# A change to a kernel

A Trainium2 kernel in raw Bass. Each change is traced through the code before it is run; then its result is given, and at the end why.

## The inputs

From the reference program:

~~~python
D_MODEL = 2048
BATCH = 1
SEQ = 256
DEPTH = 2
GRID_W = 64
CTX_LEN = 256
HD = 64
H_A = 8
D_A = H_A * HD
H_B = 12
HKV_B = 4
D_B = H_B * HD
KV_B = HKV_B * HD
H_C = 6
NOPE_C = 128
ROPE_DIM = 64
QK_C = NOPE_C + ROPE_DIM
V_C = 128
D_C = H_C * V_C
Q_LORA = 768
KV_LORA = 512
D_MIX = D_A + D_B + D_C
N_IN = 3 * D_A + D_B + 2 * KV_B + Q_LORA + KV_LORA + ROPE_DIM + D_MIX
NA_ROWS = 8
NA_COLS = 16
SW_WINDOW = 128
SW_BLOCK = 128
Q_BLOCK = 128
ROPE_BASE = 10000.0
ADA_SCALE = 0.5
EPS = 1e-6
NEG_INF = -1e30
DEPTH_2 = 1
N_META = 16
POOL_WIDTH = D_MODEL
POOL_WINDOWS = (2, 4, 8, 16)
N_POOL_GROUPS = len(POOL_WINDOWS)
POOL_GROUP = POOL_WIDTH // N_POOL_GROUPS
CONV_WIDTH = D_MODEL
CONV_K = 3
N_BRANCHES = 2
FFN_HIDDEN = ((8 * D_MODEL // 3 + 255) // 256) * 256
IN_PROJ_WIDTH = POOL_WIDTH + 3 * CONV_WIDTH + N_BRANCHES * D_MODEL
_drawn_inputs = setup_inputs
def setup_inputs(seed=0):
    out = dict(first_inputs(seed))
    for name, value in second_inputs(seed + 1).items():
        if name != "x":
            out[name + "_2"] = value
    return out
def setup_inputs(seed=0):
    import zlib
    import numpy as np
    out = dict(_drawn_inputs(seed))
    spreads = {}
    factors = {'norm_w': 8.0,
     'b_ada': 8.0,
     'qn_a': 8.0,
     'kn_a': 8.0,
     'rpb_a': 8.0,
     'qn_b': 8.0,
     'kn_b': 8.0,
     'sink_b': 8.0,
     'qa_norm': 8.0,
     'kva_norm': 8.0,
     'w_qb': 3.327,
     'qn_c': 8.0,
     'kn_c': 8.0,
     'norm_mix_g_2': 2.993,
     'b_gate_2': 8.0,
     'pool_scale_2': 47.021,
     'norm_ffn_g_2': 20.173,
     'norm_final_g_2': 7.772}
    for name, (base, spread) in spreads.items():
        noise = np.random.default_rng([zlib.crc32(name.encode()), seed]).standard_normal(out[name].shape)
        drawn = base * np.exp(spread * noise) if base else spread * noise
        out[name] = __import__('jax').numpy.asarray(drawn.astype(out[name].dtype))
    for name, factor in factors.items():
        out[name] = (out[name] * factor).astype(out[name].dtype)
    return out
~~~

## The kernel

This version passes the check below. Parts that the changes do not touch are left out, as marked.

~~~python
import concourse.bass as bass
import numpy as np
from concourse import mybir
F32 = mybir.dt.float32
F32R = mybir.dt.float32r
ALU = mybir.AluOpType
ACT = mybir.ActivationFunctionType
AXX = mybir.AxisListType.X
P = 128
D = 2048
DT = D // P
L = 256
# ... lines 13 to 22 left out
NS = L + HD
WEIGHTS_AT, ONE_AT, TWO_AT = 64, 64, 0
LATER = 192
PW = 520
FFN = 5632
FT = FFN // P
WINDOWS = (2, 4, 8, 16)
EPS = 1e-6
NEG = -1e30
BIG = 3e38
CH = 1024
RAW = 4
RAW_OPEN = 8
RING = 3
LEAD = 2
ADA_FIRST = 8
ADA_ORDER = [0, 4, 1, 5, 2, 6, 3, 7] + list(range(8, 24))
# ... lines 40 to 45 stand in the diff
T_QN = 22
UNITS = (("B", 0), ("B", 1), ("C", 0), ("B", 2), ("B", 3), ("C", 1), ("B", 4), ("B", 5), ("A", 0), ("C", 2), ("A", 1),
         ("A", 2), ("A", 3))
def rows_of(kind, tile):
    return {"A": [tile], "B": [4 + tile], "C": [10 + 2 * tile, 11 + 2 * tile]}[kind]
Y_ORDER = [y for unit in UNITS for y in rows_of(*unit)]
def table(fields):
    at, out = 0, {}
    for name, n in fields:
        out[name] = (at, at + n)
        at += n
    return out, at
CONST, NCONST = table([
    ("ident", P), ("fold", HD), ("band", 5 * P), ("cols", GRID_W), ("cos", 2 * HD), ("sin", 2 * HD), ("mean", 1), ("sum4", 2),
    ("eps", 1)])
PARAM, NPARAM = table([
    ("b_ada", 2 * 48), ("norm_w", 2 * DT), ("qn_a", 2), ("kn_a", 2), ("qn_b", 2), ("kn_b", 2),
# ... lines 63 to 69 left out
    def up(self, *keys):
        self.n += self.step
        for k in keys:
            self.table[k if isinstance(k, tuple) else (k,)] = self.n
        return self.sem, self.step
    def at(self, *key):
        return self.sem, self.table[key] if Sig.known else 0
# ... lines 77 to 79 left out
    def then_inc(self, sem, step):
        return self
    def wait_ge(self, sem, n):
        return self
    def emit(self, *args, **kwargs):
        return self
    matmul = transpose = activation = tensor_tensor = tensor_scalar = scalar_tensor_tensor = emit
    tensor_copy = tensor_reduce = tensor_tensor_reduce = reciprocal = memset = dma_start = emit
class Group:
    def __init__(self, kind, layer, index, kt, width, cols, n, x, pieces, source, ready=None):
        self.kind, self.layer, self.index, self.kt, self.width, self.cols = kind, layer, index, kt, width, cols
        self.n, self.x, self.pieces, self.source, self.ready = n, x, pieces, source, ready
        self.kpc = CH // width
        self.nch = -(-kt // self.kpc)
        self.base = self.before = self.after = self.id = None
        self.ending = self.nch - 2 if kind in OUT_KINDS and index == 3 else None
OUT_KINDS = ("wout", "wo", "down")
# ... lines 97 to 102 stand in the diff
    cq, ckv, kpe, z = 2816, 3584, 4096, 4160
    nq = L if l else 2 * L
    tq, tk = nq // P, 4
# ... lines 106 to 113 stand in the diff
                           ("kvb", cols_of(kb, 256) + cols_of(vb, 256), tk), ("qb", hb[:8], tq),
                           ("ka", cols_of(ka, 512), tk), ("qa", cols_of(qa, 512), tq),
                           ("va", cols_of(va, 512), tk)):
        first.append(Group(kind, l, 0, DT, 512, cols, P * tt, "h", tt + 2, "w_in", "h" if l and kind == "ckv" else None))
    if l:
        first.insert(0, first.pop(5))
    for i in range(3):
        c = [(h * QK_C + a, h * QK_C + a + HD) for h in (2 * i, 2 * i + 1) for a in range(0, QK_C, HD)]
        second.append(Group("wqb", l, i, 6, 384, c, nq, "cq", tq + 2, "w_qb", "cq" if i == 0 else None))
    for i in range(3):
        second.append(Group("wkvb", l, i, 4, 512, cols_of(512 * i, 512), 512, "ckv", tk + 2, "w_kvb",
                            "ckv" if i == 0 else None))
    for i in range(4):
        third.append(Group("wout", l, i, DT, 512, [(512 * i, 512 * i + 512)], nq, "y", 4, "w_out",
                           "y" if i == 0 else None))
    return first, second, third
def tail_groups():
# ... lines 131 to 133 left out
    for g in range(4):
        mix.append(Group("u", None, g, DT, 512, span(512 * g), L + WINDOWS[g], "hn", 4, "w_in_2", "hn_mix" if g == 0 else None))
    for j in range(4):
        mix.append(Group("gc", None, j, DT, 512, span(2 * D + 512 * j), L + 2, "hn", 1, "w_in_2"))
        if j == 0:
            for g in range(4):
                mix.append(Group("ya", None, g, 4, 512, [(0, 512)], L, "pooled", 1, "pool_w_2", "pooled"))
        mix.append(Group("v", None, j, DT, 512, span(3 * D + 512 * j), L + 2, "hn", 1, "w_in_2"))
        mix.append(Group("gb", None, j, DT, 512, span(D + 512 * j), L, "latent", 4, "w_in_2"))
    for j in range(4):
        mix.append(Group("ga", None, j, DT, 512, span(4 * D + 512 * j), L, "latent", 4, "w_in_2"))
        mix.append(Group("gbr", None, j, DT, 512, span(5 * D + 512 * j), L, "latent", 1, "w_in_2"))
        mix.append(Group("mix", None, j, DT, 512, span(512 * j), L, "conv", 4, "conv_out_w_2",
                         "conv" if j == 0 else None))
    for j in range(4):
        mix.append(Group("wo", None, j, DT, 512, span(512 * j), L, "mixed", 4, "w_o_2", "mixed" if j == 0 else None))
    for g in range(FT // 2):
        ffn.append(Group("ffn", None, g, DT, 512, [(256 * g, 256 * g + 256), (FFN + 256 * g, FFN + 256 * g + 256)], L,
                         "hn", 2, "w_gate_up_2", "hn_ffn" if g == 0 else None))
    for j in range(4):
        ffn.append(Group("down", None, j, FT, 512, span(512 * j), L, "ffn", 4, "w_down_2", "ffn" if j == 0 else None))
# ... lines 155 to 157 left out
        self.kind, self.tile = UNITS[unit]
        self.layer, self.s, self.unit, self.stream, self.qt = layer, s, unit, stream, qt
# ... lines 160 to 164 left out
def slots_of(l):
    streams = 1 if l else 2
    places = [(u, c, q) for u in range(len(UNITS)) for c in range(streams) for q in range(2)]
    return [Slot(l, s, u, c, q, streams) for s, (u, c, q) in enumerate(places)]
def gates_of(l):
    return [(u, h, y) for u, unit in enumerate(UNITS) for h, y in enumerate(rows_of(*unit))]
class Plan:
    def __init__(self):
        self.steps, self.splits, self.groups, self.loads = [], [], [], []
        self.pending, self.turn, self.owner = [], 0, {0: None, 4: None}
        self.queue, self.at, self.left = [], 0, {}
        self.homes, self.before, self.more = [], [], []
    def add(self, *step):
        self.steps.append(step)
    def take(self):
        g, c = self.queue[self.at]
        self.at += 1
        self.splits.append((g, c, len(self.loads)))
        self.loads.append((g, c))
# ... lines 184 to 189 left out
    def enqueue(self, groups):
        for g in groups:
            g.id, g.m0 = len(self.groups), len(self.queue)
            self.groups.append(g)
            self.queue += [(g, c) for c in range(g.nch)]
    def gemm(self, groups):
        for _ in self.chunks(groups):
            pass
    def chunks(self, groups, made_before=0):
        for g in groups:
            g.base = 4 * self.turn
            self.turn ^= 1
            g.before, self.owner[g.base] = self.owner[g.base], g
        for g, after in zip(groups, groups[1:] + [None]):
            g.after, g.starts = None, True
            done = 0
            waiting, self.pending = self.pending, []
            made = made_before if g is groups[0] else 0
            for c in range(g.nch):
                if g.ready in ("h", "hn_mix", "hn_ffn", "cq", "y"):
                    upto = min(g.kt, 2 * c + 4)
                    for k in range(made, upto):
                        self.add("make", g, k)
                    made = max(made, upto)
                if g.kind == "wqb" and (g.index == 1 or g.index == 2 and c == 0):
                    self.add("make_kv", g.layer, 3 * (g.index - 1) + c)
                opening = g.id == 0
# ... lines 217 to 223 stand in the diff
                elif not closing:
                    self.add("chunk", g, c)
                self.last_chunk = g, c
                if opening:
# ... lines 228 to 239 stand in the diff
    def place_loads(self):
        turn, last = list(range(RAW)), {}
        for n in range(len(self.loads)):
            for a, b, more in self.more:
                if n == a:
                    turn = turn + more
                if n == b:
                    turn = [h for h in turn if h not in more]
            home = turn.pop(0)
            turn.append(home)
            self.homes.append(home)
            self.before.append(last.get(home))
            last[home] = n
    def flush(self):
        for p in self.pending:
            self.add("evac", *p)
        self.pending = []
    def mod_queue(self, groups):
        self.mods = [(g, c) for g in groups for c in range(8)]
    def mod(self, n=1):
        for _ in range(n):
            if self.mods:
                g, c = self.mods.pop(0)
                self.add("mod", g, c, len(self.loads))
                self.loads.append(("mod", g, c))
    def ada(self, g, c):
        self.add("ada", g, c, len(self.loads))
        self.loads.append(("ada", g, c))
def make_plan():
    pl = Plan()
# ... lines 270 to 272 left out
    for first, second, third in layers:
        every += first + second + third
    every += mix + ffn
    pl.enqueue(every)
    pl.add("start")
    for k in range(DT):
        pl.add("square", "x", k)
    opening = layers[0][0]
    chunks = pl.chunks(opening, DT)
    for i in range(ADA_FIRST):
        for c in range(8):
            pl.ada(i, c)
            if c == 7:
                pl.add("ada_row", i)
            if i == 1 and c in (2, 6):
                pl.split()
            if i == 0 and c == 3:
# ... lines 290 to 302 stand in the diff
    pl.add("scale", 0, 3)
    for k in range(12, DT):
        pl.add("make", opening[0], k)
    pl.mod_queue(MOD_FIRST)
    pl.add("load_conditions", 0)
    for _ in chunks:
        g, c = pl.last_chunk
# ... lines 310 to 316 stand in the diff
            pl.add("scale", l, None)
            pl.seam("layer", l)
            pl.mod_queue(MOD_LAST)
            chunks = pl.chunks(first)
            next(chunks)
            next(chunks)
            pl.add("load_conditions", 2)
            for _ in chunks:
                g, c = pl.last_chunk
                if g is first[1] and c == 4:
                    pl.add("conditions", 2)
                if g.id > first[1].id and (c % 2 or g.kind in ("kvb", "ka")):
                    pl.mod()
            assert not pl.mods
        pl.add("rq", l)
        pl.gemm(second)
        pl.flush()
        pl.add("barrier", ("gemm", l))
        pl.left[l] = pl.owner
        pl.turn, pl.owner = 0, {0: None, 4: None}
        slots = slots_of(l)
        for s in range(len(slots)):
            pl.add("score", l, slots, s)
            pl.add("att", l, slots, s)
            if s >= len(slots) - 3:
                pl.add("make", third[0], s - len(slots) + 3)
# ... lines 343 to 350 left out
        for _ in chunks:
            g, c = pl.last_chunk
            if l == 0:
                if g.index == 0 and c == 6:
                    pl.add("conditions", 1)
                if g.index and (g.index < 3 or c < g.ending):
                    pl.mod(2 if g.index < 3 and c == 0 else 1)
# ... lines 358 to 368 left out
def build(nc, d):
    pl = make_plan()
# ... lines 371 to 377 left out
    a_ev, v_ev, p_ev, e_ev = sig("a_ev"), sig("v_ev"), sig("p_ev"), sig("e_ev")
# ... lines 379 to 386 left out
    z_out = [sig(f"z_out{m}", 16) for m in range(4)]
# ... lines 388 to 391 left out
    by_engine = {"PE": (used, tile_done, ada_used, e_ev, scored, turned, valued), "AC": (hi, a_ev, a_copied, exped),
                 "VE": (lo, v_ev, maxed, normed, v_copied, y_made), "PO": (p_ev, second_normed)}
    place = [(nc.sbuf_base + 63) // 64 * 64]
    def region(nbytes):
        at = place[0]
# ... lines 397 to 399 left out
    def sb(name, shape, dt, at):
        return nc.alloc_sbuf_tensor_at("sb_" + name, list(shape), dt, offset=at)
# ... lines 402 to 437 left out
    SC = sb("scr", [P, 12, 512], F32, s_at)
# ... lines 439 to 467 left out
    PS = nc.alloc_psum_tensor("ps", [P, 8, 512], F32)
# ... lines 469 to 475 left out
    def two(v, stride):
        return bass.AP(v.tensor, v.offset, [list(v.ap[0]), [stride, 2], [1, 256]])
# ... lines 478 to 531 left out
    arow = SC[:, 11, :]
# ... lines 533 to 536 left out
    def conditions_of(i, t):
        a, b = (SC[:, 8 * t:8 * t + 4, :] if i == 1 else T[:, T_QA + 4 * t:T_QA + 4 * t + 4, :]), "p a b -> p (a b)"
# ... lines 539 to 553 left out
    def made_of(t):
        return SC[:, 2 + t if t < 3 else 7, :], SC[:, 5 + t % 2, 256 * (t // 2):256 * (t // 2) + 256]
# ... lines 556 to 558 left out
    def squares_of(tag):
        if tag == "x":
            return SC[:, 5, :], [SC[:, 6, :], SC[:, 7, :]], 512, 5, DT
        if tag == 0:
            return SC[:, 5, :], [SC[:, 6, :], SC[:, 7, :]], 512, 3, DT - 4
# ... lines 564 to 572 left out
    def token_tiles(n):
        return [(t, a, min(P, n - a)) for t, a in enumerate(range(0, n, P))]
    def read_of(n):
# ... lines 576 to 578 left out
        if what[0] == "mod":
            return v_ev.at("mod", what[1], what[2])
        return lo.at(what[0].id, what[1])
    def sync_engine(SP):
# ... lines 583 to 585 left out
        for n, what in enumerate(pl.loads):
            h = pl.homes[n]
            if pl.before[n] is not None:
                SP.wait_ge(*read_of(pl.before[n]))
            width = CH
            if what[0] not in ("ada", "mod"):
                g, c = what
                width = min(g.kpc, g.kt - c * g.kpc) * g.width
            SP.dma_start(raw_of(n)[:, 0:width], d["stream"][n][:, 0:width]).then_inc(*raw_in[h].up(n))
# ... lines 595 to 599 left out
    def tensor_engine(PE):
# ... lines 601 to 618 left out
        def mean(tag, buf, first, last, *keys):
            n, bank = squares_of(tag)[2:4]
            for t, a, w in token_tiles(n):
                mm = PE.matmul(PS[0:w, bank, t:t + 1], buf[:, a:a + w], C("mean"), start=first and t == 0, stop=last,
# ... lines 623 to 636 left out
            elif g.ready == "ckv":
                PE.wait_ge(*v_ev.at("ckv_lo", g.layer, k))
            elif g.ready == "y":
                PE.wait_ge(*v_ev.at("y_lo", g.layer, k))
            elif g.ready in ("hn_mix", "hn_ffn"):
                PE.wait_ge(*v_ev.at(g.ready, k))
            elif g.ready == "pooled":
                PE.wait_ge(*v_ev.at("pooled", 4 * g.index + k))
            elif g.ready in ("conv", "mixed"):
                PE.wait_ge(*v_ev.at(g.ready, k))
            elif g.ready == "ffn":
                PE.wait_ge(*v_ev.at("ffn", k))
        def banks_left(g):
            for e in drains[g.kind]:
                PE.wait_ge(*{"a": a_ev, "v": v_ev, "p": p_ev}[e].at("free", g.id))
        def banks_free(g):
            if g.before is not None:
# ... lines 654 to 660 stand in the diff
            PE.wait_ge(*lo.at(g.id, c))
            if c == 0 and g.starts:
                banks_free(g)
            if c == 0 and g.kind == "wout" and g.index < 2:
                attention_left(g.layer, g.index)
            ks = range(c * g.kpc, min(g.kt, (c + 1) * g.kpc))
            for j, k in enumerate(ks):
                ready(g, k)
                if k == g.kt - 1 and g.after is not None:
                    banks_free(g.after)
                w0 = j * g.width
                xh, xl = parts(g, k)
                if g.kind in X_KINDS:
                    wh, wl = whi[:, s, w0:w0 + g.width], wlo[:, s, w0:w0 + g.width]
                    for t in range(g.n // P):
                        o = PS[:, g.base + t, 0:g.width]
                        xt = slice(P * t, P * t + P)
                        PE.matmul(o, xh[:, xt], wh, start=k == 0, stop=False)
# ... lines 679 to 685 stand in the diff
                            PE.matmul(o, whi[:, s, w], xh, start=k == 0, stop=False)
                            mm = PE.matmul(o, whi[:, s, w], xl, start=False, stop=k == g.kt - 1)
                            continue
                        PE.matmul(o, whi[:, s, w], xh, start=k == 0, stop=False)
                        PE.matmul(o, whi[:, s, w], xl, start=False, stop=False)
                        mm = PE.matmul(o, wlo[:, s, w], xh, start=False, stop=k == g.kt - 1)
            mm.then_inc(*used.up((g.id, c), *([("done", g.id)] if c == g.nch - 1 else [])))
        def ending(g):
            for c in (g.ending, g.ending + 1):
                PE.wait_ge(*lo.at(g.id, c))
            for t in range(4):
                o = PS[:, g.base + t, 0:g.n]
                for c in (g.ending, g.ending + 1):
                    s = (g.m0 + c) % RING
                    for j, k in enumerate(range(c * g.kpc, (c + 1) * g.kpc)):
                        xh, xl = parts(g, k)
                        w = slice(j * g.width + t * P, j * g.width + t * P + P)
# ... lines 703 to 705 left out
                    if t == 3:
                        mm.then_inc(*used.up((g.id, c), *([("done", g.id)] if c > g.ending else [])))
                if t < 3:
                    mm.then_inc(*tile_done.up((g.id, t)))
        def evac(g, p):
            l = g.layer
            if g.kind == "kpe":
                if p == 0:
                    PE.wait_ge(*a_ev.at("kpt", l))
                    for t in range(4):
                        mm = PE.matmul(PS[:, g.base, t * P:t * P + HD], SC[:, 7, t * P:(t + 1) * P], C("fold"), start=True,
                                       stop=True)
                    mm.then_inc(*e_ev.up(("kpt", l)))
            elif g.kind in X_KINDS and g.kind != "va":
# ... lines 720 to 722 left out
                q, r = made_of(t) if g.kind in LATENT else (SC[:, 2 + t % 3, :], SC[:, 5 + t % 2, :])
# ... lines 724 to 728 left out
                b = g.base + t
# ... lines 730 to 738 left out
            elif g.kind in ("wout", "wo", "down"):
# ... lines 740 to 742 left out
                if k == DT - 2:
                    PE.wait_ge(*v_ev.at("sq", tag, DT - 3))
                    PE.wait_ge(*v_ev.at("free", before_last(g).id))
# ... lines 746 to 749 left out
        def before_last(g):
            return pl.groups[g.id - 1]
# ... lines 752 to 785 left out
        def values(l, slots, s):
# ... lines 787 to 790 left out
            if prior is not None:
                PE.wait_ge(*y_made.at(l, *prior))
            kts = (2, 3) if t.stream else (0, 1, 2, 3)
            if t.kind == "C":
                for h in range(2):
                    a = P * (2 * t.tile + h)
                    for i, kt in enumerate(kts):
                        mm = PE.matmul(PS[:, O_BANK, 256 * h:256 * h + 256], VC[:, kt, a:a + P], pt_of(t, h)[:, i, :],
                                       start=i == 0, stop=i == len(kts) - 1)
            else:
                v, a = (VA, P * t.tile) if t.kind == "A" else (VB, P * (t.tile // 3))
                for i, kt in enumerate(kts):
# ... lines 803 to 819 left out
        for st in pl.steps:
# ... lines 821 to 826 left out
            elif st[0] == "ending":
                ending(st[1])
# ... lines 829 to 838 left out
            elif st[0] == "layer":
                rstd_rows("x" if st[1] == 0 else 0)
                if st[1]:
                    PE.wait_ge(*v_ev.at("rstd", 0))
            elif st[0] in ("tail", "ffn"):
                tag = 1 if st[0] == "tail" else "wo"
                rstd_rows(tag)
                PE.wait_ge(*v_ev.at("rstd", tag))
            elif st[0] == "final":
                rstd_rows("down")
            elif st[0] == "barrier":
                barrier(None, "PE", st[1])
    O_BANK = 6
    def o_prior(t):
        if t.stream:
            return (t.unit, 0) if t.kind == "C" else None
        return (t.unit - 1, 0 if t.layer else 1) if t.unit else None
    def barrier(eng, name, at):
        for s in by_engine[name]:
            s.table["bar", at] = s.n
        for other, sigs in by_engine.items():
            if other != name and eng is not None:
                for s in sigs:
# ... lines 862 to 869 stand in the diff
            g, c, n = pl.splits[m]
            s = m % RING
            width = min(g.kpc, g.kt - c * g.kpc) * g.width
            AC.wait_ge(*raw_in[pl.homes[n]].at(n))
            if m >= RING:
                was = pl.splits[m - RING]
                AC.wait_ge(*used.at(was[0].id, was[1]))
            AC.activation(whi[:, s, 0:width], raw_of(n)[:, 0:width], ACT.Copy).then_inc(*hi.up((g.id, c)))
        def ada_row(g):
            AC.wait_ge(*ada_used.at(g, 7))
            if g:
                AC.wait_ge(*e_ev.at("ada", g - 1))
            AC.activation(arow, PS[:, ada_bank(g), :], ACT.Copy).then_inc(*a_ev.up(("arow", g)))
        def square(tag, k):
            acc, bufs, n, _, npool = squares_of(tag)
            src = square_source(tag, k)
            if tag == "x":
# ... lines 887 to 909 left out
            ins.then_inc(*a_ev.up(("root", tag)))
        def make_h(l, k):
            i = k % 2
            AC.wait_ge(*v_ev.at("xs", l, k))
            if k >= 2:
                AC.wait_ge(*v_ev.at("h", l, k - 2))
            for t in range(2):
                c = slice(256 * t, 256 * t + 256)
                ins = AC.activation(SC[:, 3 + i, c], SC[:, 1 + i, c], ACT.Identity, bias=ada[:, 48 * l + k, t:t + 1])
            ins.then_inc(*a_ev.up(("hb", l, k)))
            AC.wait_ge(*a_ev.last())
            if k == 0 and l:
                AC.wait_ge(*used.at("done", layer_last[l - 1].id))
            AC.activation(hl[l][0][:, k, :], SC[:, 3 + i, :], ACT.Copy).then_inc(*a_ev.up(("h", l, k)))
        def make_hn(tag, k):
            n = N2 if tag == "hn_mix" else L
            AC.wait_ge(*v_ev.at("xs", tag, k))
# ... lines 927 to 940 stand in the diff
                if p == 0:
                    AC.wait_ge(*v_ev.at("mod", MOD_LAST[-1] if l else MOD_FIRST[-1], 7))
                if p < 4:
                    AC.activation(VA[:, p, :], PS[:, g.base + p, :], ACT.Copy).then_inc(
                        *a_ev.up(("va", l, p), *([("free", gid)] if p == 3 else [])))
            elif g.kind in X_KINDS:
                heads(g, p)
            elif g.kind in ("wout", "wo", "down"):
                tag = {"wout": l, "wo": "wo", "down": "down"}[g.kind]
                k = 4 * g.index + p
                AC.wait_ge(*v_ev.at("x", tag, k))
                if tag == 1 and k == 0:
                    AC.wait_ge(*meta_in.at("in"))
                square(tag, k)
            elif g.kind == "u":
                k = 4 * g.index + p
                if k == 0:
# ... lines 958 to 960 left out
                AC.activation(T2[:, 4 * (p % 2), 16 + N2 - g.n:16 + N2], PS[:, g.base + p, 0:g.n], ACT.Copy).then_inc(
                    *a_ev.up(("u", k), *([("free", gid)] if p == 3 else [])))
                AC.wait_ge(*v_ev.at("pool_sum", k))
                AC.activation(PH[:, k, 0:L], T2[:, 4 * (p % 2) + 3, 0:L], ACT.Copy).then_inc(*a_ev.up(("pooled", k)))
            elif g.kind == "gc":
                if g.index:
                    AC.wait_ge(*v_ev.at("conv_read", g.index - 1))
                for m in range(4):
                    ins = AC.activation(CV[:, m, META - 2:N2], PS[:, g.base + m, 0:g.n], ACT.Copy)
                ins.then_inc(*a_ev.up(("gc", g.index), ("free", gid)))
# ... lines 971 to 974 left out
            elif g.kind == "ga":
# ... lines 976 to 978 left out
                AC.activation(T3[:, 2 + p % 2, 0:L], PS[:, g.base + p, 0:L], ACT.Sigmoid,
                              bias=Pm("b_gate", k)).then_inc(
                    *a_ev.up(("ga", k), *([("free", gid)] if p == 3 else [])))
            elif g.kind == "gbr":
                if g.index:
                    AC.wait_ge(*v_ev.at("mix_read", g.index - 1))
                for m in range(4):
                    ins = AC.activation(G4[:, m, 0:L], PS[:, g.base + m, 0:L], ACT.Sigmoid,
                                        bias=Pm("b_gate", DT + 4 * g.index + m))
                ins.then_inc(*a_ev.up(("gbr", g.index), ("free", gid)))
# ... lines 989 to 992 left out
            elif g.kind == "ffn":
# ... lines 994 to 998 left out
                AC.activation(T3[:, 2 + p, 0:L], PS[:, g.base + p, 0:L], ACT.Silu).then_inc(
                    *a_ev.up(("silu", f), *([("free", gid)] if p == 1 else [])))
                AC.wait_ge(*v_ev.at("ffn_y", f))
                AC.activation(FH[:, f, 0:L], T3[:, p, 0:L], ACT.Copy).then_inc(*a_ev.up(("ffn", f)))
        def kpe(g, p):
            l = g.layer
            if p == 0:
                AC.activation(SC[:, 7, :], PS[:, g.base, :], ACT.Copy).then_inc(*a_ev.up(("kpt", l)))
                AC.wait_ge(*e_ev.at("kpt", l))
            t = p
            AC.activation(SC[:, 5, t * HD:(t + 1) * HD], PS[:, g.base, t * P:t * P + HD], ACT.Copy).then_inc(
                *a_ev.up(("kp", l, t)))
            AC.activation(SC[:, 5, 256 + t * HD:256 + (t + 1) * HD], PS[:, g.base, t * P:t * P + HD], ACT.Square,
                          accum_out=sk[:, t:t + 1]).then_inc(
                *a_ev.up(("sk", l, t), *([("free", g.id)] if t == 3 else [])))
        squared = {}
        def heads(g, p):
# ... lines 1016 to 1018 left out
            elif g.kind not in LATENT and p < nt:
                t = p
                key = (g.id, t)
                sq = SC[:, t % 2, :]
                src = PS[:, g.base + t, :]
# ... lines 1024 to 1045 left out
            if t >= 0:
                key = (g.id, t)
                b = PS[:, g.base + t, :]
                tok = slice(P * t, P * t + P)
                lat = t < 2
                free = [("free", g.id)] if t == nt - 1 else []
                AC.wait_ge(*e_ev.at("pb", *key))
                def out(tile, n, src, scale):
                    o = T[:, tile:tile + n, tok]
                    i = b[:, src * P:(src + n) * P].rearrange("p (a b) -> p a b", b=P)
                    if scale is None:
# ... lines 1057 to 1070 left out
                elif g.kind in ("qa", "ka"):
                    if t == 0:
                        AC.wait_ge(*v_ev.at("mod", MOD_LAST[-1] if l else MOD_FIRST[-1], 7))
# ... lines 1074 to 1082 left out
                ins.then_inc(*a_ev.up(("pa", *key), *free))
        def latent_heads(g, p):
            l, nt = g.layer, g.n // P
            if p == 0:
                for t in range(nt):
                    sq, src = SC[:, t % 2, :], PS[:, g.base + t, :]
# ... lines 1089 to 1100 left out
            elif g.kind == "wkvb":
                AC.wait_ge(*v_ev.at("rckv", l))
                for t in range(nt):
                    AC.activation(VC[:, t, 2 * P * g.index:2 * P * g.index + 2 * P].rearrange("p (h c) -> p h c", c=P),
                                  PS[:, g.base + t, :].rearrange("p (h c) -> p h c", c=256)[:, :, P:256], ACT.Copy,
                                  scale=rq[:, t, 2:3]).then_inc(*a_ev.up(("read", g.id, t)))
        def conditions(i):
            for t in range(1 if i == 2 else 2):
                v = conditions_of(i, t)
                AC.wait_ge(*cond_in[t].at(i))
                AC.activation(v, v, ACT.Silu).then_inc(
# ... lines 1112 to 1117 left out
        def make_cq(l, k):
# ... lines 1119 to 1121 left out
            if k == 2:
                AC.wait_ge(*used.at("done", first_last[l].id))
# ... lines 1124 to 1144 left out
        def att(l, slots, s):
            if 2 <= s < len(slots) + 2:
# ... lines 1147 to 1149 left out
                if prior is not None:
# ... lines 1151 to 1154 left out
        for st in pl.steps:
            if st[0] == "start":
# ... lines 1157 to 1159 left out
                AC.activation(cond[:, :, 0:2], param[:, a0:a0 + 2 * DT].rearrange("p (a b) -> p a b", b=2),
                              ACT.Silu).then_inc(*a_ev.up(("cond",)))
# ... lines 1162 to 1168 left out
            elif st[0] == "layer":
                if st[2] is not None:
# ... lines 1171 to 1177 left out
            elif st[0] == "make":
# ... lines 1179 to 1206 left out
    def unit_of(l, y):
        return next(u for u, unit in enumerate(UNITS) if y in rows_of(*unit)), 0 if l else 1
# ... lines 1209 to 1214 left out
    def vector_engine(VE):
        def mine(ins, *keys):
            return ins.then_inc(*v_ev.up(*keys))
        def split(m):
            g, c, n = pl.splits[m]
            s = m % RING
            width = min(g.kpc, g.kt - c * g.kpc) * g.width
            VE.wait_ge(*hi.at(g.id, c))
            if g.kind == "kpe":
                v = whi[:, s, 0:width].rearrange("p (a b) -> p a b", b=P)[:, :, HD:P]
                w_ = raw_of(n)[:, 0:width].rearrange("p (a b) -> p a b", b=P)[:, :, HD:P]
                VE.tensor_tensor(v, w_, v.bitcast(F32), ALU.subtract).then_inc(*lo.up((g.id, c)))
                return
            VE.tensor_tensor(wlo[:, s, 0:width], raw_of(n)[:, 0:width], whi[:, s, 0:width].bitcast(F32),
# ... lines 1229 to 1239 left out
        def mod(g, c, n):
            i, (m, half) = part_of(g), divmod(c, 2)
            VE.wait_ge(*raw_in[pl.homes[n]].at(n))
            if c == 0 and g == (MOD_FIRST, MOD_SEAM, MOD_LAST)[i][0]:
                VE.wait_ge(*a_ev.at("conditions", i))
            j = 4 * ADA_ORDER[g] + m
            for t in range(streams_of(g)):
                first = ada[:, j, t:t + 1] if half else Pm("b_ada", j)
                made = raw_of(n) if t else products_of(g)
                if t == 0 and (c or g - 1 in (MOD_FIRST, MOD_SEAM, MOD_LAST)[i]):
                    VE.wait_ge(*v_ev.at("half", *((g, c - 1) if c else (g - 1, 7)), t))
                elif half:
                    VE.wait_ge(*v_ev.at("half", g, c - 1, t))
                VE.tensor_tensor_reduce(made, raw_of(n), conditions_of(i, t)[:, CH * half:CH * half + CH], 1.0,
                                        first, ALU.mult, ALU.add, ada[:, j, t:t + 1]).then_inc(
                    *v_ev.up(("half", g, c, t), *([("mod", g, c)] if t == streams_of(g) - 1 else []),
                             *([("ada", g)] if c == 7 else [])))
# ... lines 1257 to 1271 left out
        def rstd(tag, dst, m=None):
# ... lines 1273 to 1279 left out
            if m is not None:
                split(m)
            VE.wait_ge(*e_ev.at("rows", tag))
            VE.tensor_copy(dst[:, 0:n], PS[:, bank, 0:n]).then_inc(*v_ev.up(("rstd", tag)))
# ... lines 1284 to 1292 left out
        def scaled(l, k):
            if k >= 2:
                VE.wait_ge(*a_ev.at("hb", l, k - 2))
            for t in range(2):
                c = slice(256 * t, 256 * t + 256)
                ins = VE.scalar_tensor_tensor(SC[:, 1 + k % 2, c], T[:, k, c], amul[:, k, t:t + 1], SC[:, 0, c],
                                              ALU.mult, ALU.mult)
            ins.then_inc(*v_ev.up(("xs", l, k)))
        def make_h(l, k):
# ... lines 1302 to 1307 left out
            VE.tensor_tensor(hl[l][1][:, k, :], SC[:, 3 + k % 2, :], hl[l][0][:, k, :].bitcast(F32), ALU.subtract).then_inc(
# ... lines 1309 to 1326 left out
        def evac(g, p):
            l, gid = g.layer, g.id
            if g.ending is not None:
                VE.wait_ge(*(tile_done.at(gid, p) if p < 3 else used.at("done", gid)))
            elif p == 0:
                VE.wait_ge(*used.at("done", gid))
            if g.kind in X_KINDS and g.kind != "va":
                heads(g, p)
            elif g.kind == "wout":
# ... lines 1336 to 1338 left out
                for t in range(1 if l else 2):
                    c = slice(256 * t, 256 * t + 256)
                    o = RES[:, k, META:] if l else T[:, k, c]
                    ins = VE.scalar_tensor_tensor(o, PS[:, g.base + p, c], ada[:, 48 * l + 2 * DT + k, t:t + 1],
                                                  T[:, 16 + k, c], ALU.mult, ALU.add)
                ins.then_inc(*v_ev.up(("x", l, k), *([("free", gid)] if p == 3 else [])))
                last_squares(l, k)
            elif g.kind in ("wo", "down"):
                k = 4 * g.index + p
                VE.tensor_tensor(RES[:, k, META:], RES[:, k, META:], PS[:, g.base + p, 0:L], ALU.add).then_inc(
                    *v_ev.up(("x", g.kind, k), *([("free", gid)] if p == 3 else [])))
# ... lines 1350 to 1353 left out
            elif g.kind == "u":
                k, w_ = 4 * g.index + p, WINDOWS[g.index]
                base = 4 * (p % 2)
# ... lines 1357 to 1362 left out
                src, step = base, 1
                while step < w_:
                    dst = base + 1 + (src - base) % 2
# ... lines 1366 to 1370 left out
                VE.scalar_tensor_tensor(T2[:, base + 3, 0:L], T2[:, src, 16 + META:16 + N2], 1.0 / w_,
                                        T2[:, base, 16 + META:16 + N2], ALU.mult, ALU.subtract).then_inc(
                    *v_ev.up(("pool_sum", k)))
                VE.wait_ge(*a_ev.at("pooled", k))
                VE.tensor_tensor(PL[:, k, 0:L], T2[:, base + 3, 0:L], PH[:, k, 0:L].bitcast(F32), ALU.subtract).then_inc(
                    *v_ev.up(("pooled", k)))
            elif g.kind == "ya":
                for m in range(4):
                    k = 4 * g.index + m
                    ins = VE.tensor_scalar(YA[:, k, 0:L], PS[:, g.base + m, 0:L], Pm("pool_scale", k), None, ALU.mult)
                ins.then_inc(*v_ev.up(("ya", g.index), ("free", gid)))
            elif g.kind == "v":
                VE.wait_ge(*a_ev.at("gc", g.index))
                for m in range(4):
                    o = CV[:, m, META - 2:N2]
                    ins = VE.tensor_tensor(o, o, PS[:, g.base + m, 0:g.n], ALU.mult)
                ins.then_inc(*v_ev.up(("cv", g.index), ("free", gid)))
            elif g.kind == "gb":
# ... lines 1389 to 1399 left out
                VE.tensor_tensor(Y, Y, PS[:, g.base + p, 0:L], ALU.mult).then_inc(
                    *v_ev.up(("conv_y", k), *([("free", gid), ("conv_read", g.index)] if p == 3 else [])))
# ... lines 1402 to 1409 left out
            elif g.kind == "mix":
# ... lines 1411 to 1416 left out
                VE.tensor_tensor(Y, PS[:, g.base + p, 0:L], G4[:, p, 0:L], ALU.mult).then_inc(
                    *v_ev.up(*([("free", gid), ("mix_read", g.index)] if p == 3 else [])))
# ... lines 1419 to 1423 left out
            elif g.kind == "ffn":
# ... lines 1425 to 1429 left out
                VE.tensor_tensor(Y, T3[:, 2 + p, 0:L], PS[:, g.base + 2 + p, 0:L], ALU.mult).then_inc(
                    *v_ev.up(("ffn_y", f), *([("free", gid)] if p == 1 else [])))
                VE.wait_ge(*a_ev.at("ffn", f))
                VE.tensor_tensor(FL[:, f, 0:L], Y, FH[:, f, 0:L].bitcast(F32), ALU.subtract).then_inc(*v_ev.up(("ffn", f)))
        def heads(g, p):
# ... lines 1435 to 1437 left out
            elif g.kind not in LATENT and p < nt:
                t = p
                key = (g.id, t)
                sq, q, r = SC[:, t % 2, :], SC[:, 2 + t % 3, :], SC[:, 5 + t % 2, :]
                src = PS[:, g.base + t, :]
# ... lines 1443 to 1471 left out
            if t >= 0:
                key = (g.id, t)
                free = [("free", g.id)] if t == nt - 1 else []
                if g.kind in LATENT:
# ... lines 1476 to 1478 left out
                    o, i = tile[:, P * t:P * t + P], PS[:, g.base + t, 2 * P:3 * P]
                    ins = VE.tensor_copy(o, i) if t < 2 else VE.tensor_scalar(o, i, w_, None, ALU.mult)
                    ins.then_inc(*v_ev.up(("pv", *key), *free))
                elif free:
                    v_ev.table["free", g.id] = v_ev.n
        def latent_heads(g, p):
# ... lines 1485 to 1490 left out
            if p == 0:
                if g.kind == "wqb" and g.index == 0:
                    latent_norms(l)
                for t in range(nt):
                    VE.wait_ge(*a_ev.at("sqh", g.id, t))
                    VE.tensor_reduce(one[:, t, :], SC[:, t % 2, 0:2 * step].rearrange("p (h c) -> p h c", c=step), AXX,
# ... lines 1497 to 1512 left out
            for t in range(nt):
                q, r = made_of(t)
                src = PS[:, g.base + t, :]
# ... lines 1516 to 1570 left out
        def score(l, slots, s):
            t = slots[s]
            for h in range(2):
# ... lines 1574 to 1579 left out
                first = nsink[:, i:i + 1] if t.kind == "B" else BIG
                VE.tensor_tensor_reduce(p_of(t, h), PS[:, 2 * (s % 2) + h, 0:t.nk], mask_of(t, h), -1.0, first, ALU.add,
                                        ALU.min, stat[:, s % 4, 0, h:h + 1]).then_inc(*maxed.up((l, s, h)))
        def att(l, slots, s):
# ... lines 1584 to 1591 left out
            if 2 <= s < len(slots) + 2:
# ... lines 1593 to 1595 left out
                if prior is not None:
# ... lines 1597 to 1600 left out
            if t is not None:
# ... lines 1602 to 1604 left out
                for h, y in enumerate(ys):
# ... lines 1606 to 1611 left out
        for st in pl.steps:
            if st[0] == "start":
                VE.wait_ge(*param_in.at("in"))
                for l in range(DEPTH):
                    for j, (name, scale) in enumerate((("qn_a", HD ** -0.5), ("qn_b", HD ** -0.5),
# ... lines 1617 to 1628 left out
            elif st[0] == "mod":
                mod(*st[1:])
            elif st[0] == "layer":
                rstd("x" if st[1] == 0 else 0, SC[:, 0, :], st[2])
            elif st[0] == "scale":
                layer_scale(*st[1:])
            elif st[0] == "tail":
                rstd(1, T2[:, 1, :], st[1])
            elif st[0] == "ffn":
                rstd("wo", T2[:, 1, :], st[1])
            elif st[0] == "make":
# ... lines 1640 to 1660 left out
            elif st[0] == "final":
# ... lines 1662 to 1664 left out
                rstd("down", T4[:, 1, :])
# ... lines 1666 to 1670 left out
    for g in pl.groups:
        if g.kind == "wout" and g.index == 3:
            layer_last[g.layer] = g
    def pool_engine(PO):
# ... lines 1675 to 1683 left out
        def make_rope(l):
            PO.wait_ge(*rope_in.at(l))
            for j, name in enumerate(("cos", "sin")):
# ... lines 1687 to 1702 left out
        def heads(g, p):
# ... lines 1704 to 1710 left out
            q, r = SC[:, 2 + t % 3, :], SC[:, 5 + t % 2, :]
# ... lines 1712 to 1731 left out
        def kpe(g, t):
            l = g.layer
            PO.wait_ge(*a_ev.at("kp", l, t))
            src = SC[:, 5, t * HD:(t + 1) * HD]
            if t >= 2:
                PO.tensor_copy(KP[:, t, :], src).then_inc(*p_ev.up(("kp", l, t), *([("free", g.id)] if t == 3 else [])))
                return
            r = SC[:, 6, t * HD:(t + 1) * HD]
# ... lines 1740 to 1751 left out
        def load_conditions(i):
            if i == 0:
                PO.wait_ge(*v_ev.at("xs", 0, DT - 1))
                for h in (RAW, RAW + 1):
                    PO.wait_ge(*read_of(max(n for n, home in enumerate(pl.homes) if home == h)))
# ... lines 1757 to 1769 left out
            PO.memset(bias[t][:, 8, :], 0.0).then_inc(*p_ev.up())
        def mask_bias(l, t, h):
            if h == 0:
                PO.wait_ge(*bias_in[t].at(l))
            v = bias[t][:, h, :].rearrange("p (b c) -> p b c", c=GRID_W)
            PO.tensor_tensor(v, v, C("cols").unsqueeze(1).to_broadcast([P, 4, GRID_W]), ALU.add).then_inc(
                *p_ev.up(*([("bias", l, t)] if h == H_A - 1 else [])))
        for st in pl.steps:
            if st[0] == "start":
                PO.memset(cond[:, :, :], 0.0).then_inc(*p_ev.up(("cond0",)))
                PO.dma_start(const[:, :], d["const"]).then_inc(*const_in.up("in"))
                PO.wait_ge(*a_ev.at("sq", "x", DT - 1))
                load_rope(0)
                PO.wait_ge(*const_in.at("in"))
                make_rope(0)
            elif st[0] == "load_conditions":
                load_conditions(st[1])
# ... lines 1787 to 1795 stand in the diff
                    heads(g, p)
                elif g.kind in ("wout", "wo", "down"):
                    square({"wout": g.layer, "wo": "wo", "down": "down"}[g.kind], 4 * g.index + p)
                    if g.kind == "wout" and g.layer == 0 and p == 3:
                        keep_x(g.index)
            elif st[0] == "barrier":
                barrier(PO, "PO", st[1])
                l = st[1][1]
                for i in range(2):
                    load_z(l, i)
            elif st[0] == "score":
                l, slots, s = st[1:]
                t = slots[s]
                if t.kind == "B":
                    if s >= 3:
                        PO.wait_ge(*turned.at(l, s - 3, 1))
                    i = H_B * l + 2 * t.tile
                    PO.tensor_copy(pair_of(t)[:, :, t.nk], nsink[:, i:i + 2]).then_inc(*p_ev.up(("sink", l, s)))
            elif st[0] == "att":
# ... lines 1815 to 1826 left out
                if t is not None and t.ends_unit:
                    for i, (u, h, y) in enumerate(gates_of(l)):
# ... lines 1829 to 1893 left out
def pack(inputs):
# ... lines 1895 to 1897 left out
    y_rows = list(range(512)) + [512 + h * HD + e for h in B_ORDER for e in range(HD)] + list(range(1280, 2048))
    y_rows = [r for y in Y_ORDER for r in y_rows[y * P:y * P + P]]
    w_out = f["w_out"][:, y_rows, :]
    for n, what in enumerate(loads):
        if what[0] == "mod":
# ... lines 1903 to 1907 left out
        if what[0] == "ada":
# ... lines 1909 to 1911 left out
            k0, nk, cols, width = 2 * c, 2, [(a % 12 * 512, a % 12 * 512 + 512)], 512
        else:
            g, c = what
            w = w_out if g.source == "w_out" else f[g.source]
            if g.layer is not None:
# ... lines 1917 to 1919 left out
            k0, nk, cols, width = c * g.kpc, min(g.kpc, g.kt - c * g.kpc), g.cols, g.width
        blk = w[k0 * P:(k0 + nk) * P].reshape(nk, P, -1)
        dst = stream[n, :, :nk * width].reshape(P, nk, width)
        at = 0
# ... lines 1924 to 1966 left out
    for j, w in enumerate((f["qn_b"], f["kn_b"], f["qn_c"][:, NOPE:], f["kn_c"][:, NOPE:])):
# ... lines 1968 to 1987 left out
~~~

## The check

Each version is built for the chip and then run in the instruction-level simulator with its race detector on. The run must end, and the outputs must be finite and agree with the reference within bounds. A version can fail by a data race, a semaphore race, a deadlock, NaN or inf, wrong values, a read of memory that it has not written, or a refusal by the build. The simulator fills memory that was never written with NaN and refuses most reads of bytes that still belong to an earlier tile.

## Change 1, to the kernel above

~~~diff
--- before.py
+++ after.py
@@ -40,6 +40,8 @@
 MOD_FIRST = list(range(8, 17))
 MOD_SEAM = [17, 18, 19]
 MOD_LAST = [20, 21, 22, 23]
+TURN_AT = 1
+OPEN_AT = ((5, 7), (2, 4))
 BIAS_STEPS = ((6, 14), (2, 6))
 B_ORDER = [h for g in (0, 6) for a in range(g, g + 3) for h in (a, a + 3)]
 T_QB, T_KB, T_VB, T_QA, T_KA, T_VA, T_CQ, T_CKV = 0, 6, 8, 10, 14, 18, 22, 28
@@ -97,6 +99,8 @@
 X_KINDS = ("ckv", "cq0", "cq1", "kvb", "qb", "ka", "qa", "va", "wqb", "wkvb")
 def cols_of(a, n, step=HD):
     return [(c, c + step) for c in range(a, a + n, step)]
+Z_PARTS = [[(0, 6), (6, 10), (10, 14), (14, 16)], [(0, 4), (4, 8), (8, 12), (12, 16)]]
+Z_ORDER = [[4, 5, 0, 1, 2, 3] + list(range(6, 16)), list(range(16))]
 def layer_groups(l):
     qa, ka, va = 0, 512, 1024
     qb, kb, vb = 1536, 2304, 2560
@@ -106,8 +110,9 @@
     hb = [(qb + h * HD, qb + h * HD + HD) for h in B_ORDER]
     zc = cols_of(z, 512) + [(z + 512 + h * HD, z + 512 + h * HD + HD) for h in B_ORDER] + cols_of(z + 1280, 768)
     first, second, third = [], [], []
-    for i in range(4):
-        first.append(Group("z", l, i, DT, 512, zc[8 * i:8 * i + 8], nq, "h", 4, "w_in", "h" if i == 0 and l == 0 else None))
+    for i, (a, b) in enumerate(Z_PARTS[l]):
+        first.append(Group("z", l, i, DT, P * (b - a), zc[2 * a:2 * b], nq, "h", b - a, "w_in",
+                           "h" if i == 0 and l == 0 else None))
     first.append(Group("kpe", l, 0, DT, P, [(kpe, kpe + HD)] * 2, 512, "h", 4, "w_in"))
     for kind, cols, tt in (("ckv", cols_of(ckv, 512), tk), ("cq0", cols_of(cq, 512), tq),
                            ("cq1", cols_of(cq + 512, 256) + hb[8:], tq),
@@ -217,7 +222,7 @@
                 closing = g.ending is not None and c > g.ending
                 while len(self.splits) < g.m0 + c + 1 + LEAD - opening - closing and self.at < len(self.queue):
                     self.split()
-                if c == g.nch - 1 and after is not None and done == len(waiting):
+                if c == g.nch - 1 and after is not None and done == len(waiting) and not opening:
                     g.after = after
                 if c == g.ending:
                     self.add("ending", g)
@@ -228,12 +233,12 @@
                     self.split()
                 if g.kind in ("wout", "wo", "down") and g.index == 2 and c == 0:
                     self.add("sqrt_table")
-                upto = -(-(c + 1) * len(waiting) // g.nch)
+                upto = min(c + 2, 6) if g is self.groups[1] else -(-(c + 1) * len(waiting) // g.nch)
                 for p in waiting[done:upto]:
                     self.add("evac", *p)
                 done = upto
                 yield c
-            self.pending = [(g, p) for p in range(g.pieces)]
+            self.pending = [(g, p) for p in ((4, 5, 0, 1, 2, 3) if g.pieces == 6 and g.kind == "z" else range(g.pieces))]
         for g in groups:
             if g.after is not None:
                 g.after.starts = False
@@ -290,13 +295,13 @@
                 pl.add("mean", "x")
             if i == 0 and c == 5:
                 pl.add("layer", 0, None)
-            if c == 3 and i:
+            if c == TURN_AT and i:
                 pl.add("ada_turn", i - 1)
                 if i % 2 == 0:
                     pl.add("scale", 0, i // 2 - 1)
-            if c >= 4 and i and i % 2 == 0:
-                pl.add("make", opening[0], 2 * i - 4 + c - 4)
-            if i % 2 and i > 1 and (c == 1 or c == 5 and i < 7):
+            if TURN_AT < c <= TURN_AT + 4 and i and i % 2 == 0:
+                pl.add("make", opening[0], 2 * i - 4 + c - TURN_AT - 1)
+            if i > 1 and c in OPEN_AT[i % 2]:
                 next(chunks)
     pl.more.append((0, len(pl.loads), list(range(RAW, RAW + RAW_OPEN))))
     pl.add("ada_turn", ADA_FIRST - 1)
@@ -310,7 +315,7 @@
         if g.id == 1 and c == 2:
             pl.add("conditions", 0)
         if g.id > 1 or g.id == 1 and c >= 3:
-            pl.mod(2 if g.kind == "z" and c % 4 == 0 else 1)
+            pl.mod(2 if g.kind == "z" and c % 2 == 0 else 1)
     assert not pl.mods
     for l, (first, second, third) in enumerate(layers):
         if l:
@@ -654,7 +659,6 @@
                 banks_left(g.before)
             if g is pl.groups[1]:
                 PE.wait_ge(*v_ev.at("ada", ADA_FIRST - 1))
-                PE.wait_ge(*v_ev.at("rstd", "x"))
         def chunk(g, c):
             m = g.m0 + c
             s = m % RING
@@ -679,7 +683,9 @@
                         PE.matmul(o, xh[:, xt], wl, start=False, stop=False)
                         mm = PE.matmul(o, xl[:, xt], wh, start=False, stop=k == g.kt - 1)
                 else:
-                    for t in range(g.width // P):
+                    for t in (2, 3, 0, 1) if g is pl.groups[1] else range(g.width // P):
+                        if g is pl.groups[1] and k == 0 and t == 0:
+                            PE.wait_ge(*a_ev.at("z", 0, 5))
                         o = PS[:, g.base + t, 0:g.n]
                         w = slice(w0 + t * P, w0 + t * P + P)
                         if g.kind == "kpe":
@@ -862,8 +868,8 @@
                     if s.table.get(("bar", at), 0):
                         eng.wait_ge(*s.at("bar", at))
     def z_stored(eng, l):
-        for m in range(4):
-            eng.wait_ge(*z_out[m].at(l, 3))
+        for at in range(12, 16):
+            eng.wait_ge(*z_out[at % 4].at(l, Z_ORDER[l][at]))
     first_last = [next(g for g in pl.groups if g.kind == "va" and g.layer == l) for l in range(DEPTH)]
     def scalar_engine(AC):
         def split(m):
@@ -927,14 +933,15 @@
             AC.activation(NH[:, k, NS - n:], T2[:, 4 + k % 2, 0:n], ACT.Copy).then_inc(*a_ev.up((tag, k)))
         def evac(g, p):
             l, gid = g.layer, g.id
-            if p == 0 and g.ending is None:
+            if g.ending is None and p == (4 if g.pieces == 6 and g.kind == "z" else 0):
                 AC.wait_ge(*used.at("done", gid))
             if g.kind == "z":
-                i = 4 * g.index + p
-                if g.index:
-                    AC.wait_ge(*z_out[p].at(l, g.index - 1))
-                AC.activation(SC[:, 8 + p, 0:g.n], PS[:, g.base + p, 0:g.n], ACT.Silu).then_inc(
-                    *a_ev.up(("z", l, i), *([("free", gid)] if p == 3 else [])))
+                i = Z_PARTS[l][g.index][0] + p
+                at = Z_ORDER[l].index(i)
+                if at >= 4:
+                    AC.wait_ge(*z_out[at % 4].at(l, Z_ORDER[l][at - 4]))
+                AC.activation(SC[:, 8 + at % 4, 0:g.n], PS[:, g.base + p, 0:g.n], ACT.Silu).then_inc(
+                    *a_ev.up(("z", l, i), *([("free", gid)] if p == min(3, g.pieces - 1) else [])))
             elif g.kind == "kpe":
                 kpe(g, p)
             elif g.kind == "va":
@@ -1787,9 +1794,10 @@
             elif st[0] == "evac":
                 g, p = st[1:]
                 if g.kind == "z":
-                    i = 4 * g.index + p
+                    i = Z_PARTS[g.layer][g.index][0] + p
+                    at = Z_ORDER[g.layer].index(i)
                     PO.wait_ge(*a_ev.at("z", g.layer, i))
-                    PO.dma_start(d["z"][i][:, 0:g.n], SC[:, 8 + p, 0:g.n]).then_inc(*z_out[p].up((g.layer, g.index)))
+                    PO.dma_start(d["z"][i][:, 0:g.n], SC[:, 8 + at % 4, 0:g.n]).then_inc(*z_out[at % 4].up((g.layer, i)))
                 elif g.kind == "kpe":
                     kpe(g, p)
                 elif g.kind in X_KINDS and g.kind != "va":
~~~

### Trace

1. Hunks in order.
 - Constants: `TURN_AT = 1` and `OPEN_AT` appear.
 - `Z_PARTS` and `Z_ORDER` appear. Layer 0's z groups become 6, 4, 4 and 2 tiles wide, layer 1's stay 4 each.
 - `chunks`: no `g.after` when `opening`, an evacuation rate of its own for `groups[1]`, and pending order 4,5,0,1,2,3 for the six-tile group.
 - `make_plan`: ada turns, makes and opening chunks move, and so does the `pl.mod` rate.
 - PE: the `("rstd","x")` wait goes. `groups[1]` runs tiles 2,3,0,1 with a wait on `("z", 0, 5)`.
 - `z_stored`, AC `evac` and the PO z store index SC 8..11 and `z_out` by `at % 4`.

2. Shapes. Group 0 has width 768, so kpc = 1024//768 = 1 and nch = 16. Groups 1 and 2 have width 512, kpc 2, nch 8. Group 3 has width 256, kpc 4, nch 4. `zc[2*a:2*b]` gives 12, 8, 8 and 4 column spans of 64, which are 768, 512, 512 and 256 columns. A split's width is at most 1024, which fits a ring slot. `pack` uses the same kpc, width and cols, so the contents agree.

3. Opening order. `OPEN_AT[i % 2]` with i = 2..7 fires at i=2 c=5,7; i=3 c=2,4; i=4 c=5,7; i=5 c=2,4; i=6 c=5,7; i=7 c=2,4. These are chunks 0..11. Makes at even i and c=2..5 have k = 2i-4+c-2: i=2 gives 0..3, i=4 gives 4..7, i=6 gives 8..11. Chunk 0 (k=0) comes after make 3, chunk 4 at i=4 c=5 after make 7, chunk 8 after make 11. Chunks 12..15 run in the later loop, after makes 12..15. `scale` i//2-1 directly follows `ada_turn` i-1 at c=1 and precedes the makes at c=2. Nothing is used before it is made in the plan.

4. Ring. Two splits precede chunk 0. For an opening chunk the loop asks for c+2 splits, and `if opening: self.split()` makes c+3. After chunk 15 there are 18. Group 1 has m0 = 16, so c=0 asks for 19, and split 18 waits on `used` of split 15, group 0's last chunk. No cycle forms there.

5. PSUM. Group 0 has base 0 and now writes banks 0..5. Does anything still hold bank 5? `squares_of("x")` names bank 5. The mean and the rows are written by PE at i=0, and VE copies the rows in `rstd` with increment `("rstd","x")` before any `xs`. Chunk 0 at i=2 consumes h k=0, whose lo half VE produces later on the same counter `v_ev`. A wait that reaches that h value includes the earlier rstd increment. The exact line in `ready` for "h" is left out, but its neighbours wait on such lo products. The removed rstd wait at group 1 is therefore covered earlier.

6. Does ada use bank 4? `ada_bank` and the destination of the turn are in left-out lines. The retained wait on `("ada", ADA_FIRST - 1)` guards group 1's first tiles, now banks 6 and 7, which fits ada living there. The printed lines neither prove nor contradict this; it remains the open risk.

7. Group 1 has base 4 and overlaps group 0 in banks 4 and 5. Group 0 has no `after`, so group 1 `starts` and passes `banks_free`. At k=0 it writes banks 6 and 7, then waits `a_ev.at("z", 0, 5)` before bank 4. AC evacuates p=4, then p=5, so z5's value also covers z4. AC reads banks 4 and 5 while PE writes 6 and 7: different banks, so no collision by the Trainium skill's PSUM page.

8. Could that wait deadlock? Before the first evacuation AC meets split 18, which needs only group 0's last chunk. With c=0, `upto = min(2, 6)` places p=4 and p=5 right after chunk 0. They wait on `used` done of group 0 and, having `at` 0 and 1, on no store. PE, inside chunk 0 of group 1, is needed by neither. It closes. The AC done wait moved to p==4, the first piece in that order, so pieces 0..3 are covered.

9. Later evacuations: c=1..4 bring `upto` to 3,4,5,6. At c=7 `done` is 6 = len(waiting), so group 2 becomes `after`, and its wait on group 0's free is satisfied by evacuations planned by c=4. The free key sits at p == 3, the last piece of the 4,5,0,1,2,3 order. Group 3 has two pieces and free at p == 1. In group 3, waiting is 4 and nch 4, so at c=3 done is 3; `after` stays None and kpe waits at its own start. ckv at base 4 needs banks 6 and 7 too; their last reader is group 1's evacuation, earlier on `a_ev` than group 3's free.

10. Staging. Order 4,5,0,1,2,3 maps to SC 8,9,10,11,8,9. z2 has at=4 and waits `z_out[0].at(0, 4)`, the store of z4; z3 waits for z5; z6 (at 6) waits on `z_out[2]` for z0. PO issues in plan order with key (layer, i), the same key. Each `z_out` has one DMA in flight, since the next write to that slot waits for the previous full count. The skill's DMA page warns about shared semaphores in flight; here that does not arise. z15 is last in slot 3, and `z_stored` takes Z_ORDER 12..15, the last store of each semaphore, in both layers.

11. SC 11 is also `arow`. z1 goes there after group 0's done. PE runs `ada_turn` 7 before chunks 12..15, so in-order matmul completion puts the arow read before that done. It closes. SC 8 and 9 are now written first, with no earlier printed reader pending.

12. Mods: `MOD_FIRST` has 9*8 = 72. Group 1 c=3..7 gives 1+2+1+2+1 = 7, group 2 gives 12, group 3 gives 6, kpe 2: 27. The next eight groups have 8 chunks each; ckv, cq0, cq1, kvb, qb reach 67 and ka passes 72. The assertion holds, and the wait on the last mod in ka's evacuation comes in qa's chunks, after it. Layer 1 has unchanged group widths, and `first.pop(5)` is still ckv.

13. `load_conditions(0)` precedes all z stores on PO and waits on xs 15 and on reads of opening homes, all earlier in the plan. AC's conditions at group 1 c=2 follow. No engine waits on a later step of itself.

14. Forecast: no printed line gives a fault. The riskiest access is group 1's write to banks 4 and 5, closed by the wait on `("z", 0, 5)`. The remainder is the unseen placement of ada's banks against bank 4, which would be a race or wrong values. A pass is expected.

Verdict before the run: it passes the check (chance of passing: 82 in 100).

### Result

The version passed the check.

## Why change 1 passed

A near version deadlocked:

~~~text
DeadlockException: Deadlock detected!
simulate(): machine quiescent with 44 timeline(s) still parked — deadlock:
  core 0 I-24943: parked on SemWait { wait: SyncWait { sync_type: semaphore, id: 115, ant_name: Some("used"), wait_mode: sem_ge_imm, wait_value: Some(17), wait_reg: None }, receive_overhead_ns: 8 }
  core 0 I-270: parked on SemWait { wait: SyncWait { sync_type: semaphore, id: 114, ant_name: Some("lo"), wait_mode: sem_ge_imm, wait_value: Some(20), wait_reg: None }, receive_overhead_ns: 0 }
[cut]
~~~

From that version to this one:

~~~diff
--- before.py
+++ after.py
@@ -234,5 +234,5 @@
                 if g.kind in ("wout", "wo", "down") and g.index == 2 and c == 0:
                     self.add("sqrt_table")
-                upto = -(-(c + 1) * len(waiting) // g.nch)
+                upto = min(c + 2, 6) if g is self.groups[1] else -(-(c + 1) * len(waiting) // g.nch)
                 for p in waiting[done:upto]:
                     self.add("evac", *p)
~~~

The weakest place is the PE wait inside chunk 0 of `groups[1]`: `PE.wait_ge(*a_ev.at("z", 0, 5))` holds tiles 0 and 1 until AC has evacuated pieces 4 and 5 of group 0.

AC must reach those evacuations without needing that chunk. `upto = min(c + 2, 6) if g is self.groups[1]` gives 2 at c=0, so both evacuations precede the splits added for c=1. By then 19 splits are queued; the last, index 18, needs only group 0's final chunk, `used` 16.

The near version's rate, `-(-(c + 1) * len(waiting) // g.nch)` with 6 waiting and 8 chunks, gives 1 at c=0 and 2 at c=1. Piece 5 then follows split index 19, requested for c=1. AC's split waits on `used` of split 16, which is group 1's chunk 0: value 16 + 1 = 17, as the message prints. PE's chunk 0 waits for piece 5, so the cycle closes.

The parked `lo` 20 is the 20th split's VE half, behind the stuck AC copy. PE is still in chunk 0, so that waiter is likely the SP load stream. The message does not print engines, nor the a_ev wait. The deciding rule comes from the code: each engine follows the plan's step order, and a split waits for its ring slot's last user.

The trace in hindsight. The forecast was right. Step 8 decided it: it places p=4 and p=5 right after chunk 0 and finds that split 18 needs only group 0's last chunk. It does not spell out the next split, index 19, whose wait on `used` 17 makes this placement necessary.

The recounts hold: 18 splits after chunk 15, `upto` 3, 4, 5, 6 for c=1..4, and 27 mods through kpe.

Step 6 rested on the unprinted `ada_bank`, and step 5 on a left-out `ready` line. The clean run with the race detector settles both doubts for the simulator. Neither has been run on a chip.

To carry over. When a consumer is made to wait in the middle of a chunk for an evacuation, place that evacuation in the plan before the first ring split that needs the same chunk finished. Count the splits and pieces for the first two chunks by hand.
